# A change to a kernel

A Trainium2 kernel in raw Bass for eight cores. Each change is traced through the code before it is run; then its result is given, and at the end why.

## The inputs

From the reference program:

~~~python
D_MODEL = 1024
BATCH = 8
SEQ = 4096
DEPTH = 2
GMLP_WIDTH = D_MODEL
GMLP_GROUPS = 8
GMLP_GROUP_DIM = GMLP_WIDTH // GMLP_GROUPS
CHUNK = 128
LRU_WIDTH = D_MODEL
LRU_HEADS = 8
LRU_HEAD_DIM = LRU_WIDTH // LRU_HEADS
CONV_WIDTH = 4
CONV_LEFT = 1
LRU_C = 8.0
N_DIRS = 2
D_FF = -(-8 * D_MODEL // (3 * 256)) * 256
N_IN = 2 * GMLP_WIDTH + 2 * LRU_WIDTH + 2 * D_MODEL
EPS = 1e-6
kernel_name = "hybrid_gmlp_rglru_encoder"
def setup_inputs(seed: int = 0) -> dict:
    key = jax.random.key(seed)
    ks = jax.random.split(key, 24)
    f32 = jnp.float32
    nrm = lambda k, shape, s: jax.random.normal(k, shape, f32) * s
    L = DEPTH
    x = jax.random.normal(ks[0], (BATCH, SEQ, D_MODEL), f32)
    norm1_g = 1.0 + nrm(ks[1], (L, D_MODEL), 0.05)
    w_in = nrm(ks[2], (L, D_MODEL, N_IN), D_MODEL ** -0.5)
    gmlp_ln_g = 1.0 + nrm(ks[3], (L, GMLP_WIDTH), 0.05)
    gmlp_ln_b = nrm(ks[4], (L, GMLP_WIDTH), 0.05)
    gmlp_w_s = nrm(ks[5], (L, GMLP_GROUPS, CHUNK, CHUNK), CHUNK ** -0.5)
    gmlp_b_s = 1.0 + nrm(ks[6], (L, GMLP_GROUPS, CHUNK), 0.1)
    conv_w = nrm(ks[7], (L, CONV_WIDTH, LRU_WIDTH), CONV_WIDTH ** -0.5)
    conv_b = nrm(ks[8], (L, LRU_WIDTH), 0.02)
    lru_w_r = nrm(ks[9], (L, N_DIRS, LRU_HEADS, LRU_HEAD_DIM, LRU_HEAD_DIM), LRU_HEAD_DIM ** -0.5)
    lru_b_r = nrm(ks[10], (L, N_DIRS, LRU_WIDTH), 0.02)
    lru_w_i = nrm(ks[11], (L, N_DIRS, LRU_HEADS, LRU_HEAD_DIM, LRU_HEAD_DIM), LRU_HEAD_DIM ** -0.5)
    lru_b_i = nrm(ks[12], (L, N_DIRS, LRU_WIDTH), 0.02)
    a_c = jax.random.uniform(ks[13], (L, N_DIRS, LRU_WIDTH), f32, 0.9, 0.999)
    a0 = a_c ** (1.0 / LRU_C)
    lru_lambda = jnp.log(a0) - jnp.log1p(-a0)
    w_out = nrm(ks[14], (L, D_MODEL, D_MODEL), D_MODEL ** -0.5)
    norm2_g = 1.0 + nrm(ks[15], (L, D_MODEL), 0.05)
    w_ffn_in = nrm(ks[16], (L, D_MODEL, 2 * D_FF), D_MODEL ** -0.5)
    w_ffn_out = nrm(ks[17], (L, D_FF, D_MODEL), D_FF ** -0.5)
    final_g = 1.0 + nrm(ks[18], (D_MODEL,), 0.05)
    return {"x": x, "norm1_g": norm1_g, "w_in": w_in, "gmlp_ln_g": gmlp_ln_g,
            "gmlp_ln_b": gmlp_ln_b, "gmlp_w_s": gmlp_w_s, "gmlp_b_s": gmlp_b_s,
            "conv_w": conv_w, "conv_b": conv_b, "lru_w_r": lru_w_r, "lru_b_r": lru_b_r,
            "lru_w_i": lru_w_i, "lru_b_i": lru_b_i, "lru_lambda": lru_lambda,
            "w_out": w_out, "norm2_g": norm2_g, "w_ffn_in": w_ffn_in,
            "w_ffn_out": w_ffn_out, "final_g": final_g}
~~~

## The kernel

This version passes the check below. Parts that the changes do not touch are left out, as marked.

~~~python
import contextlib
import numpy as np
import concourse.bass as bass
import concourse.mybir as mybir
from concourse.bass_utils import run_bass_kernel_spmd
F32 = mybir.dt.float32
BF16 = mybir.dt.bfloat16
AF = mybir.ActivationFunctionType
ALU = mybir.AluOpType
D = 1024
S = 4096
DEPTH = 2
KC = 8
# ... lines 14 to 16 left out
TT = 512
NT = S // TT
NS = TT // 128
EPS = 1e-6
N_CORES = 8
K = 1024
LO = 16512
HI = 229344
# ... lines 25 to 30 stand in the diff
        self.at = {}
        self.end = 0.0
    def pe(self, *tokens):
        for t in tokens:
            self.at[t] = self.end
            self.items.append((self.end, len(self.items), t))
            self.end += 1.0
    def put(self, at, *tokens):
        for t in tokens:
            self.at[t] = at
            self.items.append((at, len(self.items), t))
            if t[0] == "N":
                self.items.append((at + NORM_LAG, len(self.items), ("NM",) + t[1:]))
    def nudge(self, table):
        count = {}
        for i, (p, n, t) in enumerate(self.items):
            k = count[t[0]] = count.get(t[0], -1) + 1
            if t[0] in table and k < len(table[t[0]]):
                self.items[i] = (p + table[t[0]][k], n, t)
        return self
    def order(self):
        return [t for _, _, t in sorted(self.items)]
class Once:
    def __init__(self, e):
        self.e = e
        self.seen = {}
    def wait_ge(self, sem, v):
        if self.seen.get(sem, 0) < v:
            self.seen[sem] = v
            self.e.wait_ge(sem, v)
def turns(tokens, size):
    slot, prev = {}, {}
    for i, t in enumerate(tokens):
        slot[t] = i % size
# ... lines 65 to 70 stand in the diff
NUDGE_C = {
}
def plan_first():
    s = Steps()
    s.put(-9.0, ("INIT",), ("X", 0, 0), ("G1",), ("X", 0, 1), ("X", 0, 2), ("X", 0, 3), ("X", 1, 0))
    s.put(-8.9, ("VT", 0), ("BS", 0), ("WSN", 0, 0), ("WSN", 0, 1))
    for i in range(4):
        s.put(-8.0, ("WRES", "wzx", i))
    s.put(-7.0, ("N", "A", 0, 0))
    s.put(-6.9, ("WG", 0, 0, 0), ("WG", 0, 0, 1))
    s.put(-6.0, ("N", "A", 0, 1))
    s.put(-5.9, ("WRES", "wv", 0), ("WRES", "wv", 1))
    for t in range(NS):
        s.pe(("T", "A", 0, t))
        if t < 2:
            s.put(s.end - 1.5, ("N", "A", 0, t + 2))
            s.put(s.end - 0.9, ("WRES", "wu", t), ("WRES", "wga", t))
        if t == 2:
            s.put(s.end - 1.5, ("N", "A", 1, 0))
            s.put(s.end - 0.9, ("WRES", "wu", 2), ("WRES", "wga", 2), ("WRES", "wu", 3), ("WRES", "wga", 3))
    s.pe(("XE", 0), ("CON", 0, 0))
    s.put(s.end - 2.5, ("X", 1, 1))
    for c in range(KC):
        if c % 2 == 0:
            s.pe(("HALO", c // 2))
        s.pe(("ZX", 0, 0, c))
        s.put(s.end - 0.7, ("CV", 0, 0, c))
    s.put(s.end - 0.6, ("HD", 0))
    for c in range(KC):
        s.put(s.end - 0.5, ("CX", 0, 0, c))
        if c % 4 == 3:
            s.put(s.end - 0.4, ("XCST", 0, 0, c // 4))
    return s
def conv_at(s, t):
    _, l, j, c = t
    p = s.at[t]
    s.put(p + 0.3, ("CV", l, j, c))
    if l == 0:
        s.put(p + 0.35, ("CX", l, j, c))
    if c % 4 == 3:
# ... lines 111 to 117 stand in the diff
        for nb in range(2):
# ... lines 119 to 142 stand in the diff
    for t, p in sorted(at.items(), key=lambda x: x[1]):
        s.put(p, t)
    s.end = 52.0
    for c in range(KC):
        p = at[r + (c,)]
        s.put(p - 1.6, ("XCB",) + r[1:] + (c,))
        s.put(p + 0.6, ("IBX",) + r[1:] + (c,))
        s.put(max(at["GA", 0, j, c], at["U", 0, j, c]) + 0.2, ("UG", 0, j, c))
# ... lines 151 to 203 stand in the diff
    q = p + step * KC
    for h in range(2):
        s.put(q + step * h, ("SQ",) + r + (h,))
    for h in range(2):
        s.put(q + step * (2 + h), ("SQRT",) + r + (h,))
    for c in range(KC):
        s.put(q + step * (3 + c / 4), ("SC",) + r + (c,))
        if c % 4 == 3 and st:
            s.put(q + step * (4 + c / 4) + 0.6, ("HST",) + r + (c // 4,))
    s.put(q + step * 7, ("CAR",) + r)
# ... lines 214 to 220 left out
    for nb in range(2):
# ... lines 222 to 232 left out
def plan_f(i):
# ... lines 234 to 241 left out
    def vproj(b):
        for nb in range(2):
            s.pe(("V", 1, ja, b, nb))
        s.put(s.end - 0.6, ("VA", 1, ja, b))
        s.put(s.end + 0.2, ("VN", 1, ja, b))
    def gates(r, c, ibx=0.4):
        s.pe(("R",) + r + (c,))
# ... lines 249 to 264 stand in the diff
        if b < 2:
            s.put(s.end + 1.0, ("N", "2", 0, j, b))
    if ja is not None:
        for b in range(2):
            vproj(b)
# ... lines 270 to 309 left out
    elif ja is not None:
        rf = (1, 0, 0)
# ... lines 312 to 432 left out
def plan_c(j):
# ... lines 434 to 438 left out
        for nb in range(2):
# ... lines 440 to 444 left out
    def gates(r, c):
        return ("R",) + r + (c,)
# ... lines 447 to 538 left out
    with stack:
        _build(nc, stack)
    return nc
def _dram(nc, name, shape, dt, kind):
# ... lines 543 to 549 stand in the diff
    n = 0
    for s in stages:
        for p, _, t in s.items:
            items.append((base + p, n, t))
            n += 1
        base += s.end
# ... lines 556 to 575 left out
def stream_plan(order):
# ... lines 577 to 593 left out
            first_of.setdefault(n, t)
    ring = {}
    for n, t in first_of.items():
        at_turn = t[0] in ("ZX", "V", "U", "GA") and t[2] == 0
# ... lines 598 to 604 stand in the diff
        free[8 + k] = ("U", 0, 7, 2 * k + 1)
# ... lines 606 to 612 stand in the diff
        if r == 2 and seen[2] == 0:
            for m in range(4):
                free[7 + m] = ("MG", 1, 0, 2 * m + 1)
        seen[r] += 1
        slot[n], frees[n] = k, free[k]
        free[k] = ends[n]
# ... lines 619 to 627 left out
def _build(nc, stack):
# ... lines 629 to 646 left out
    GB = scratch("GB", [NT, 128, KC, TT], F32)
# ... lines 648 to 660 left out
    def TR(name, n, shape, dt, addr, pitch=None):
        sz = (4 if dt == F32 else 2) * int(np.prod(shape[1:]))
        pitch = pitch or (sz + 31) // 32 * 32
        return [T(f"{name}{i}", shape, dt, addr + i * pitch) for i in range(n)]
# ... lines 665 to 669 left out
    A_W = A_XCB + 6 * K
    QX, FFA, HVA = 64 * K, A_W, A_W + 22 * K + 128
# ... lines 672 to 723 left out
    tmp0 = TR("tmp0", 2, [128, TT], F32, Q + 20 * K) + [T("tmp0c", [128, TT], F32, A_W + 12 * K)]
    wr = TR("wr", 11, [128, 2048], BF16, 0) + [T("wra", [128, 2048], BF16, A_W + 8 * K), T("wrb", [128, 2048], BF16, A_W + 30 * K + 128)]
    xr4 = TR("xr", 4, [128, D], F32, 48 * K)
    xr5 = [T(f"xr3{i}", [128, D], F32, a) for i, a in enumerate([QX + 26 * K, 48 * K, 52 * K, 56 * K, 60 * K])]
    g2 = T("g2", [128, D], F32, QX)
    gN = T("gN", [128, D], F32, QX + 4 * K)
# ... lines 730 to 741 stand in the diff
    vn1 = TR("vn1", NS, [128, D], BF16, HVA)
    guth1 = TR("guth1", 7, [128, TT], F32, FFA + 8 * K)
    ff = TR("ff", FC, [128, TT], BF16, FFA)
    sg0 = TR("sg", 2, [128, TT], F32, A_ZB)
# ... lines 746 to 761 left out
    def banks():
        rings = {"main": [0, MAIN], "gate": [MAIN, GATE], "t": [7, 1]}
        got, before, held = {}, {}, {}
# ... lines 765 to 797 left out
    def sem(name):
        if name not in sems:
            sems[name] = stack.enter_context(nc.semaphore(name))
        return sems[name]
    n_of = number_of = lambda t: number[t]
# ... lines 803 to 808 stand in the diff
            recs.append(t[1:4])
    rec_before = {r: recs[k - 1] if k else None for k, r in enumerate(recs)}
    small = [r for r in recs if not (r[0] == 0 and r[1] == 0) and r != (1, 0, 0)]
# ... lines 812 to 845 left out
    bg_slot, bg_prev = turns([t for t in of_l(1, "G", "B") if t[2] > 0], 5)
    lh_slot, lh_prev, lh_no = {}, {}, {}
    for l in range(2):
# ... lines 849 to 856 stand in the diff
        a, b = turns(of_l(l, "XR"), (4, 5)[l])
        xr_slot.update(a)
        xr_prev.update(b)
# ... lines 860 to 863 left out
    for t in order:
# ... lines 865 to 881 left out
        elif k == "XLST":
            tally(f"xst{xr_slot['XR', 0, t[1], t[2]]}", t)
        elif k == "OUT":
            tally(f"xst{xr_slot['XR', 1, t[1], t[2]]}", t)
        elif k == "XML":
# ... lines 887 to 893 stand in the diff
        elif k == "G1":
            tally("vgN", t)
        elif k == "BS":
# ... lines 897 to 902 left out
    landed = lambda t: (sem(dma_no[t][0]), dma_no[t][1])
# ... lines 904 to 978 left out
            return sem("d_GM"), 2 * n - 1
        if k == "OP":
            return sem("d_OP"), n
# ... lines 982 to 1002 left out
    of_tile = lambda j: after(order, *[(k, 0, j, c) for k in ("ZX", "U", "GA", "G", "B") for c in range(KC)])
# ... lines 1004 to 1012 left out
    def pe(e):
        q = Once(e)
        def free(t, part=0):
# ... lines 1016 to 1052 left out
        for t in order:
# ... lines 1054 to 1062 left out
                ins.then_inc(sem("pe_T"), 1)
# ... lines 1064 to 1095 left out
            elif k == "V":
                _, l, j, b, nb = t
                free(t)
                h, lo = normed(t)
                if l == 0:
                    q.wait_ge(*cast_done(("WRES", "wv", nb)))
# ... lines 1102 to 1108 left out
            elif k == "R":
                r, c = t[1:4], t[4]
                q.wait_ge(sem("a_XCB"), n_of(("XCB",) + t[1:]))
                for i in range(2):
                    q.wait_ge(*cast_done(("WG",) + r[:2] + (i,)))
# ... lines 1114 to 1116 left out
            elif k == "GM":
                _, l, j, c = t
                q.wait_ge(sem("d_VN"), n_of(("VN", l, j, NS - 1)))
# ... lines 1120 to 1126 left out
            elif k == "OP":
                _, l, j, b, nb = t
                free(t)
# ... lines 1130 to 1136 stand in the diff
                a = streamed(t)
                for i in range(2):
                    free(t, i)
                    project(t, P(t, i), a[i], t[3] % 2 * 128, sem("pe_FI"))
            elif k == "FO":
                _, l, j, nb, i, b = t
# ... lines 1143 to 1150 left out
            elif k == "CON":
# ... lines 1152 to 1154 left out
                if n == 0:
                    q.wait_ge(sem("p_INIT"), 4)
                    q.wait_ge(*landed(("VT", l)))
                    e.transpose(out=P(t, 0, 0, 104), in_=vt[l][0:104, :], identity=ident_f[0:104, 0:104]).then_inc(sem("pe_CON"), 1)
                elif n % 2:
                    q.wait_ge(*landed(("WSN", l, h)))
# ... lines 1161 to 1189 left out
    stored0 = {}
    for t in only("YAST", "GBST"):
        if t[1] == 0:
            stored0[gt_slot[({"YAST": "U", "GBST": "G"}[t[0]],) + t[1:]]] = landed(t)
    def act(e):
        q = Once(e)
        def slot_free(t):
            before = gt_prev[t]
# ... lines 1198 to 1203 stand in the diff
                q.wait_ge(*landed(("GBST",) + before[1:]))
            elif before[0] == "B":
                q.wait_ge(sem("d_MB"), n_of(("MB",) + before[1:]))
            else:
                q.wait_ge(sem("d_GM"), 2 * n_of(("GM",) + before[1:]))
# ... lines 1209 to 1211 left out
        for t in order:
            k = t[0]
            if k == "N":
                if t[1] == "A":
                    q.wait_ge(*landed(("X",) + t[2:]))
                    if junk_prev.get(t) is not None:
                        q.wait_ge(sem("a_N"), n_of(junk_prev[t]))
                else:
                    if t[1] == "2":
                        q.wait_ge(sem("d_OP"), n_of(("OP",) + t[2:] + (1,)))
                    else:
                        l = 0 if t[1] == "1" else 1
                        q.wait_ge(sem("d_FD"), n_of(("FD", l, t[2], 1, t[3])))
                    before = hb_prev[t]
                    if before is None:
                        q.wait_ge(*made(last_use[NT - 1]))
                        q.wait_ge(sem("a_N"), n_of(("N", "A", NT - 1, NS - 1)))
                    elif before[1] != "F":
                        q.wait_ge(sem("pe_T"), n_of(("T",) + before[1:]))
# ... lines 1231 to 1235 left out
            elif k == "T":
# ... lines 1237 to 1240 left out
                elif t[1] == "1":
# ... lines 1242 to 1244 left out
                    else:
                        q.wait_ge(sem("pe_GA"), upto(("GA", 1, j + 1)))
                        q.wait_ge(*landed(("HTST", 1, j + 1)))
# ... lines 1248 to 1253 left out
                else:
                    dst = hT1
                    q.wait_ge(sem("pe_B"), upto(("B", 1, 0)))
                    if t[3] == 0:
                        q.wait_ge(*landed(("HTST", 1, 0)))
# ... lines 1259 to 1264 left out
            elif k == "ZX":
# ... lines 1266 to 1271 left out
                if l == 0:
                    half = 2 * j + c // 4 - 3
                    if half >= 0:
                        q.wait_ge(sem("d_SC"), 2 * n_of(("SC", 0, 0, half // 2, half % 2 * 4 + c % 4)) - 1)
                else:
                    q.wait_ge(sem("d_SC"), 2 * n_of(("SC",) + xm8_before[1, 1, j] + (c,)) - 1)
# ... lines 1278 to 1310 left out
                    q.wait_ge(sem("d_SC"), 2 * n_of(("SC",) + before + (c,)))
# ... lines 1312 to 1319 left out
                        q.wait_ge(sem("d_MG"), 3 * n_of(("MG", before[0], before[2], c)) - 2)
# ... lines 1321 to 1343 left out
            elif k == "V":
                _, l, j, b, nb = t
# ... lines 1346 to 1348 left out
                    q.wait_ge(sem("d_VN"), n_of(("VN",) + vg_prev[va][1:]))
# ... lines 1350 to 1365 left out
                        q.wait_ge(sem("d_VN"), n_of(("VN", 1, 0, NS - 1)))
                    else:
                        q.wait_ge(*yast_last[0, n - 4])
                        q.wait_ge(sem("d_GM"), 2 * upto(("GM", 1, 0)))
                    if k == "B" and c >= 3:
                        q.wait_ge(sem("d_MB"), n_of(("MB", 1, 0, c - 3)))
# ... lines 1372 to 1374 left out
                        q.wait_ge(sem("d_GM"), 2 * upto(("GM", 1, 0)))
                    else:
                        if before[0] == "G":
                            q.wait_ge(sem("d_MG"), 3 * n_of(("MG",) + before[1:]) - 1)
                        else:
                            q.wait_ge(sem("d_MB"), n_of(("MB",) + before[1:]))
# ... lines 1381 to 1389 left out
                    q.wait_ge(sem("d_SC"), 2 * upto(("SC", 0, 0, NT - 1)))
# ... lines 1391 to 1405 left out
    def gate_of(t):
        k, l, j, c = t
        if l == 0:
            return (res0 if k in ("U", "G") else tmp0)[gt_slot[t]]
        if k in ("U", "GA"):
            return guth1[gt_slot[t]]
        if j == 0:
            return gu8[c] if k == "G" else th3[c % 3]
        return bg3[bg_slot[t]]
# ... lines 1415 to 1418 left out
    def dve(e):
        q = Once(e)
        for t in order:
# ... lines 1422 to 1479 left out
                    e.scalar_tensor_tensor(out=x[:, 3 - i:TT], in0=P(("ZX", l, j, c), 0, 0, TT - 3 + i), scalar=colsl[0][:, i * 8 + c:i * 8 + c + 1],
                                           in1=x[:, 3 - i:TT], op0=ALU.mult, op1=ALU.add).then_inc(sem("d_CV"), 1)
# ... lines 1482 to 1512 left out
            elif k == "SC":
# ... lines 1514 to 1519 left out
                e.tensor_mul(out=i[:, c, :], in0=i[:, c, :], in1=xm_of(r, c)).then_inc(sem("d_SC"), 1)
                if not rec_first[r]:
                    q.wait_ge(sem("d_CAR"), n_of(("CAR", r[0], r[1], r[2] - 1 if r[1] == 0 else r[2] + 1)))
                q.wait_ge(sem("d_SC"), 2 * n - 1)
                e.tensor_tensor_scan(out=rv(i), data0=rv(ra), data1=rv(i), initial=0.0 if rec_first[r] else car[r[:2]][:, c:c + 1],
                                     op0=ALU.mult, op1=ALU.add).then_inc(sem("d_SC"), 1)
            elif k == "CAR":
                r = t[1:4]
                col = TT - 1 if r[1] == 0 else 0
                q.wait_ge(sem("d_SC"), 2 * upto(("SC",) + r))
                e.tensor_copy(out=car[r[:2]].rearrange("p (c o) -> p c o", o=1), in_=ib_of(r)[:, :, col:col + 1]).then_inc(sem("d_CAR"), 1)
            elif k == "V":
                _, l, j, b, nb = t
# ... lines 1533 to 1536 left out
                e.bn_stats(out=st[vg_slot[va]][:, nb, :],
                           in_=(vg0, vg1)[l][vg_slot[va]][:, nb * 512:(nb + 1) * 512]).then_inc(sem("d_V"), 1)
            elif k == "VA":
                q.wait_ge(sem("d_V"), max(n_of(("V",) + t[1:] + (nb,)) for nb in range(2)))
                e.bn_aggr(out=mv[mv_slot[t]], in_=st[vg_slot[t]]).then_inc(sem("d_VA"), 1)
            elif k == "VN":
# ... lines 1543 to 1545 left out
                if l == 0 and j > 0:
                    q.wait_ge(sem("pe_GM"), upto(("GM", 0, j - 1)))
                elif l == 1 and j < NT - 1:
                    q.wait_ge(sem("pe_GM"), upto(("GM", 1, j + 1)))
                e.tensor_scalar(out=(vn0, vn1)[l][b], in0=(vg0, vg1)[l][vg_slot[va]], scalar1=mv[mv_slot[va]][:, 0:1],
                                scalar2=lr[mv_slot[va]], op0=ALU.subtract, op1=ALU.mult).then_inc(sem("d_VN"), 1)
            elif k == "UG":
                _, l, j, c = t
                gu, th = [gate_of((a, l, j, c)) for a in ("U", "GA")]
                q.wait_ge(sem("a_U"), n_of(("U", l, j, c)))
                q.wait_ge(sem("a_GA"), n_of(("GA", l, j, c)))
                e.scalar_tensor_tensor(out=gu, in0=th, scalar=1.0, in1=gu, op0=ALU.add, op1=ALU.mult).then_inc(sem("d_UG"), 1)
            elif k == "GM":
                _, l, j, c = t
                gu, th = [gate_of((a, l, j, c)) for a in ("U", "GA")]
                q.wait_ge(sem("d_CON"), 29 * l + (23 if c < 4 else 29))
                q.wait_ge(*made(t))
                q.wait_ge(sem("d_UG"), n_of(("UG", l, j, c)))
                e.scalar_tensor_tensor(
                    out=th.rearrange("p (s q) -> p s q", s=NS), in0=P(t).rearrange("p (s q) -> p s q", s=NS),
                    scalar=colsl[l][:, 88 + c:89 + c], in1=BS[l][:, c:c + 1, :].to_broadcast([128, NS, 128]),
                    op0=ALU.mult, op1=ALU.add).then_inc(sem("d_GM"), 1)
                q.wait_ge(sem("d_GM"), 2 * n - 1)
                e.tensor_mul(out=gu, in0=gu, in1=th).then_inc(sem("d_GM"), 1)
            elif k == "MB":
                _, l, j, c = t
                gu, th = gate_of(("G", l, j, c)), gate_of(("B", l, j, c))
                q.wait_ge(sem("a_G"), n_of(("G", l, j, c)))
                q.wait_ge(sem("a_B"), n_of(("B", l, j, c)))
                e.scalar_tensor_tensor(out=gu, in0=th, scalar=1.0, in1=gu, op0=ALU.add, op1=ALU.mult).then_inc(sem("d_MB"), 1)
            elif k == "MG":
# ... lines 1577 to 1596 stand in the diff
                elif l == 0 and j < NT - 1:
                    q.wait_ge(sem("pe_OP"), n_of(("OP", 0, j + 1, NS - 1, 1)))
# ... lines 1599 to 1609 stand in the diff
                xt = (xr4, xr5)[l][xr_slot["XR", l, j, b]][:, nb * 512:(nb + 1) * 512]
                q.wait_ge(*landed(("XR", l, j, b)))
                q.wait_ge(*made(t))
                e.scalar_tensor_tensor(out=xt, in0=P(t), scalar=0.5, in1=xt, op0=ALU.mult, op1=ALU.add).then_inc(sem("d_OP"), 1)
            elif k == "FI":
# ... lines 1615 to 1617 left out
                if n == 1:
                    q.wait_ge(sem("d_VN"), n_of(("VN", 0, NT - 1, NS - 1)))
                    q.wait_ge(sem("d_CX"), upto(("CX", 0, NT - 1)))
# ... lines 1621 to 1627 left out
            elif k == "FD":
                _, l, j, nb, b = t
                xt = (xr4, xr5)[l][xr_slot["XR", l, j, b]][:, nb * 512:(nb + 1) * 512]
                q.wait_ge(sem("pe_FO"), n_of(("FO", l, j, nb, 5, b)))
                q.wait_ge(sem("d_OP"), n_of(("OP", l, j, b, nb)))
# ... lines 1633 to 1678 left out
            elif k == "L":
# ... lines 1680 to 1708 left out
                else:
# ... lines 1710 to 1713 left out
                    q.wait_ge(sem("d_CAR"), n_of(("CAR", 1, 1, 0)))
# ... lines 1715 to 1717 left out
    def pool(e):
# ... lines 1719 to 1723 left out
        def slot(key):
# ... lines 1725 to 1729 left out
        for t in order:
            k = t[0]
            if k == "INIT":
# ... lines 1733 to 1739 left out
                for h in range(2):
                    e.memset(ones[0][h], 1.0)
                q.wait_ge(sem("p_INIT"), 3)
                e.tensor_copy(out=ident_b, in_=ident_f).then_inc(sem("p_INIT"), 1)
            elif k == "ONES":
                q.wait_ge(sem("d_GM"), 2 * upto(("GM", 0, NT - 1)))
                q.wait_ge(sem("pe_OP"), n_of(("OP", 0, NT - 1, NS - 1, 1)))
                e.memset(ones[1][0], 1.0).then_inc(sem("p_ONES"), 1)
            elif k == "HZ0":
                q.wait_ge(sem("d_HD"), 5 * n_of(("HD", NT - 1)))
                e.memset(hz[1], 0.0).then_inc(sem("p_HZ0"), 1)
            elif k == "XZ":
                q.wait_ge(sem("pe_ZX"), upto(("ZX", 0, NT - 3)))
                e.memset(hTt[t[1] % 2][:, :, TT:TT + 2], 0.0).then_inc(sem("p_XZ"), 1)
            elif k == "N":
# ... lines 1755 to 1759 left out
            elif k == "VA":
                n = n_of(t)
                q.wait_ge(sem("d_VA"), n)
                if mv_prev[t] is not None:
                    q.wait_ge(sem("d_VN"), n_of(("VN",) + mv_prev[t][1:]))
# ... lines 1765 to 1771 left out
            elif k == "WG":
                l, d, i = t[1:]
                if (l, d) == (0, 1):
                    q.wait_ge(sem("d_N"), n_of(("N", "A", NT - 1, NS - 1)))
                elif (l, d) == (1, 1):
                    q.wait_ge(sem("pe_R"), 2 * upto(("R", 0, 0, NT - 1)))
                    q.wait_ge(sem("d_GM"), 2 * upto(("GM", 0, NT - 1)))
                    for a in range(5):
                        q.wait_ge(*stored0[a])
                elif (l, d) == (1, 0):
                    q.wait_ge(sem("pe_R"), 2 * upto(("R", 0, 1, 0)))
# ... lines 1783 to 1792 left out
    def sp(e):
        q = Once(e)
        def move(dst, src, t):
            e.dma_start(out=dst, in_=src).then_inc(landed(t)[0], 16)
        for t in order:
            k = t[0]
            if k == "X":
# ... lines 1800 to 1802 left out
                if before is not None:
                    q.wait_ge(sem("pe_T"), n_of(("T",) + before[1:]))
                    if before[3] == 0:
                        q.wait_ge(sem("pe_XE"), n_of(("XE", before[2] - 1)))
# ... lines 1807 to 1809 left out
            elif k == "GVEC":
                if t == ("GVEC", "g2", 0):
                    q.wait_ge(sem("d_GM"), 2 * upto(("GM", 0, NT - 1)))
                    move(g2, W["norm2_g"][0:1, :].partition_broadcast(128), t)
                elif t == ("GVEC", "gN", 1):
                    q.wait_ge(sem("pe_GM"), upto(("GM", 0, NT - 1)))
                    q.wait_ge(sem("pe_R"), 2 * upto(("R", 0, 0, NT - 1)))
                    move(gN, W["norm1_g"][1:2, :].partition_broadcast(128), t)
                elif t == ("GVEC", "g2", 1):
                    q.wait_ge(sem("d_N"), n_of(("N", "2", 0, 0, NS - 1)))
                    move(g2, W["norm2_g"][1:2, :].partition_broadcast(128), t)
                else:
                    q.wait_ge(sem("d_N"), n_of(("N", "1", 0, NS - 1)))
                    move(gN, W["final_g"].rearrange("(o d) -> o d", o=1).partition_broadcast(128), t)
            elif k == "VT":
                l = t[1]
                if l == 1:
                    q.wait_ge(sem("d_GM"), 2 * upto(("GM", 0, NT - 1)))
                    q.wait_ge(sem("pe_OP"), n_of(("OP", 0, NT - 1, NS - 1, 1)))
                for base, n, src in (
                    (0, 32, W["conv_w"][l].rearrange("k (c p) -> (k c) p", p=128)),
                    (32, 8, W["conv_b"][l].rearrange("(c p) -> c p", p=128)),
                    (40, 16, W["lru_b_r"][l].rearrange("d (c p) -> (d c) p", p=128)),
                    (56, 16, W["lru_b_i"][l].rearrange("d (c p) -> (d c) p", p=128)),
                    (72, 16, W["lru_lambda"][l].rearrange("d (c p) -> (d c) p", p=128)),
# ... lines 1835 to 1858 left out
            elif k == "HST":
                l, d, j, h = t[1:]
                q.wait_ge(sem("d_SC"), 2 * upto(("SC", l, d, j), h))
                dst = HF[j, :, 4 * h:4 * h + 4, :] if l == 0 else HB1[:, 4 * h:4 * h + 4, (j + 1) * TT:(j + 2) * TT]
                move(dst, ib[:, 4 * h:4 * h + 4, :], t)
            elif k == "YAST":
                _, l, j, c = t
                q.wait_ge(sem("d_GM"), 2 * n_of(("GM", l, j, c)))
                move(YA[j, :, c, :], gate_of(("U", l, j, c)), t)
            elif k == "GBST":
                _, l, j, c = t
                q.wait_ge(sem("d_MB"), n_of(("MB", l, j, c)))
# ... lines 1871 to 1875 left out
            elif k == "OUT":
                _, j, b = t
                q.wait_ge(sem("d_N"), n_of(("N", "F", j, b)))
                move(out[j * TT + b * 128:j * TT + (b + 1) * 128, :], xr5[xr_slot["XR", 1, j, b]], t)
            elif k == "XML":
                l, d, j, h = t[1:]
                r = (l, d, j)
                if r == (0, 1, NT - 1):
                    q.wait_ge(sem("d_SC"), 2 * (upto(("SC", 0, 0, NT - 2)) if h == 0 else upto(("SC", 0, 0, NT - 1), 0)))
                elif r == (1, 0, 0):
                    for b in range(2 * h, 2 * h + 2):
                        q.wait_ge(sem("d_N"), n_of(("N", "1", 0, b)))
                        q.wait_ge(*landed(("XLST", 0, b)))
                else:
                    q.wait_ge(sem("d_SC"), 2 * upto(("SC",) + xm8_before[r], h))
                if l == 0:
                    q.wait_ge(*landed(("XCST", 0, j, h)))
                    move(xm_group(r, h), XC[j, :, 4 * h:4 * h + 4, :], t)
                else:
                    q.wait_ge(*landed(("XCST", 1, j, h)))
                    q.wait_ge(*(landed(("XCST", 1, j - 1, h)) if j else (sem("lst0"), 16)))
                    move(xm_group(r, h), XC1[:, 4 * h:4 * h + 4, (j + 1) * TT - 1:(j + 2) * TT - 1], t)
            elif k == "LH":
                _, l, j, c = t
                n = n_of(t)
                s = lh_slot[t]
# ... lines 1902 to 1909 stand in the diff
                    q.wait_ge(sem("d_MG"), 3 * upto(("MG", 0, 0)))
                    q.wait_ge(sem("pe_GM"), upto(("GM", 1, 0)))
                if l == 0:
                    q.wait_ge(*landed(("HST", 0, 0, j, c // 4)))
                    src = HF[j, :, c, :]
                else:
                    q.wait_ge(*landed(("HST", 1, 1, j, c // 4)))
# ... lines 1917 to 1925 stand in the diff
                _, l, j, b = t
                before = xr_prev[t]
                if l == 0:
                    if before is None:
                        q.wait_ge(sem("pe_GA"), n_of(("GA", 0, NT - 1, 2 * xr_slot[t] + 1)))
                    else:
                        q.wait_ge(sem("d_N"), n_of(("N", "1") + before[2:]))
                        q.wait_ge(*landed(("XLST",) + before[2:]))
                    move(xr4[xr_slot[t]], x_in[j * TT + b * 128:j * TT + (b + 1) * 128, :], t)
                else:
                    if before is None:
                        q.wait_ge(sem("d_CV"), 3 * upto(("CV", 1, 0)))
                        q.wait_ge(sem("d_SC"), 2 * upto(("SC", 1, 0, 0)))
                    else:
                        q.wait_ge(*landed(("OUT",) + before[2:]))
                    q.wait_ge(*landed(("XLST", j, b)))
                    move(xr5[xr_slot[t]], XL[j, :, b, :], t)
            elif k == "HL":
# ... lines 1944 to 1946 left out
                else:
                    q.wait_ge(sem("pe_B"), upto(("B", 1, j - 1)))
                q.wait_ge(*landed(("HTST", l, j)))
                move(hTa, HT[j], t)
            elif k == "W":
                n = t[1]
                before = wfree[n]
                if before[0] == "MG":
                    q.wait_ge(sem("d_CAR"), n_of(("CAR", 1, 0, 0)))
                    q.wait_ge(sem("d_MG"), 3 * n_of(before))
# ... lines 1957 to 1988 left out
~~~

## The check

Each version is built for the chip and then run in the instruction-level simulator with its race detector on. The run must end, and the outputs must be finite and agree with the reference within bounds. A version can fail by a data race, a semaphore race, a deadlock, NaN or inf, wrong values, a read of memory that it has not written, or a refusal by the build. The simulator fills memory that was never written with NaN and refuses most reads of bytes that still belong to an earlier tile.

## Change 1, to the kernel above

~~~diff
--- before.py
+++ after.py
@@ -25,6 +25,7 @@
 NCAST = 24
 MAIN, GATE = 5, 2
 NORM_LAG = 1.3
+DIRECT = 4
 class Steps:
     def __init__(self):
         self.items = []
@@ -65,6 +66,8 @@
         prev[t] = tokens[i - size] if i >= size else None
     return slot, prev
 NUDGE_A = {
+}
+NUDGE_L = {
 }
 NUDGE_F = {
 }
@@ -111,7 +114,6 @@
         s.put(p + 3.2, ("XCST", l, j, c // 4))
 def plan_a(j):
     s = Steps()
-    last = j == NT - 1
     r = ("R", 0, 0, j)
     at = {}
     for b in range(NS):
@@ -119,24 +121,16 @@
             at["V", 0, j, b, nb] = 2.0 * b + nb
     for c in range(KC):
         at[r + (c,)] = 1.8 * c + 2.6
-        if last:
-            at["GA", 0, j, c] = 9.0 + 5.0 * c
-            at["U", 0, j, c] = 9.1 + 5.0 * c
-            at["GM", 0, j, c] = 9.4 + 5.0 * c
-            at["G", 0, j, c] = 11.0 + 5.0 * (c // 2 * 2) + c % 2 * 0.1
-            at["B", 0, j, c] = 16.0 + 5.0 * (c // 2 * 2) + c % 2 * 0.1
-        else:
-            at["GA", 0, j, c] = 16.0 + 4.5 * c
-            at["U", 0, j, c] = 17.0 + 4.5 * c
-            at["GM", 0, j, c] = 17.6 + 4.5 * c
-            at["G", 0, j, c] = 10.0 + 9.0 * (c // 2) + c % 2 * 0.5 + 8.0 * (j == 0)
-            at["B", 0, j, c] = 14.0 + 9.0 * (c // 2) + c % 2 * 0.5 + 8.0 * (j == 0)
-            at["ZX", 0, j + 1, c] = 12.0 + 4.4 * c
-    if not last:
-        for b in range(NS):
-            at["T", "A", j + 1, b] = 0.6 + 3.0 * b
-        if j + 2 < NT:
-            at["XE", j + 1] = 10.9
+        at["GA", 0, j, c] = 16.0 + 4.5 * c
+        at["U", 0, j, c] = 17.0 + 4.5 * c
+        at["GM", 0, j, c] = 17.6 + 4.5 * c
+        at["G", 0, j, c] = 10.0 + 9.0 * (c // 2) + c % 2 * 0.5 if j else 44.0 + 2.0 * c
+        at["B", 0, j, c] = 14.0 + 9.0 * (c // 2) + c % 2 * 0.5 if j else 46.0 + 2.0 * c
+        at["ZX", 0, j + 1, c] = 12.0 + 4.4 * c
+    for b in range(NS):
+        at["T", "A", j + 1, b] = 0.6 + 3.0 * b
+    if j + 2 < NT:
+        at["XE", j + 1] = 10.9
     if j == 0:
         for n in range(1, 5):
             at["CON", 0, n] = 9.1 + 0.2 * n
@@ -151,53 +145,104 @@
         s.put(at["GM", 0, j, c] + 1.8, ("YAST", 0, j, c))
         s.put(at["B", 0, j, c] + 0.9, ("MB", 0, j, c))
         s.put(at["B", 0, j, c] + 1.8, ("GBST", 0, j, c))
-        if not last:
-            conv_at(s, ("ZX", 0, j + 1, c))
-    if not last:
-        s.put(11.5, ("HD", j + 1))
-    q = 17.0 if not last else 16.0
+        conv_at(s, ("ZX", 0, j + 1, c))
+    s.put(11.5, ("HD", j + 1))
     for c in range(KC):
-        s.put(q + 0.2 * c, ("EXP",) + r[1:] + (c,))
-        s.put(q + 6.0 + (3.6 if not last else 1.5) * c, ("SC",) + r[1:] + (c,))
+        s.put(17.0 + 0.2 * c, ("EXP",) + r[1:] + (c,))
+        s.put(23.0 + 3.6 * c, ("SC",) + r[1:] + (c,))
     for h in range(2):
-        s.put(q + 2.0 + 0.1 * h, ("SQ",) + r[1:] + (h,))
-        s.put(q + 3.5 + 0.1 * h, ("SQRT",) + r[1:] + (h,))
-        s.put(q + 7.5 + (3.6 if not last else 1.5) * (4 * h + 3), ("HST", 0, 0, j, h))
-    s.put(q + 6.2 + (3.6 if not last else 1.5) * 7, ("CAR",) + r[1:])
+        s.put(19.0 + 0.1 * h, ("SQ",) + r[1:] + (h,))
+        s.put(20.5 + 0.1 * h, ("SQRT",) + r[1:] + (h,))
+        s.put(24.5 + 3.6 * (4 * h + 3), ("HST", 0, 0, j, h))
+    s.put(23.2 + 3.6 * 7, ("CAR",) + r[1:])
     for b in range(NS):
         s.put(2.0 * b + 1.4, ("VA", 0, j, b))
         s.put(2.0 * b + 2.4, ("VN", 0, j, b))
-    if not last:
-        for b in range(1, NS):
-            s.put(0.6 + 3.0 * b - 3.0, ("N", "A", j + 1, b))
-        s.put(0.6 + 0.5, ("X", j + 1, 2))
-        s.put(0.6 + 3.5, ("X", j + 1, 3))
-        if j + 2 < NT:
-            s.put(7.9, ("N", "A", j + 2, 0))
-            s.put(0.6 + 6.5, ("X", j + 2, 0))
-            s.put(12.5, ("X", j + 2, 1))
-        else:
-            s.put(7.9, ("XZ", j + 1))
+    for b in range(1, NS):
+        s.put(0.6 + 3.0 * b - 3.0, ("N", "A", j + 1, b))
+    s.put(1.1, ("X", j + 1, 2))
+    s.put(4.1, ("X", j + 1, 3))
+    if j + 2 < NT:
+        s.put(7.9, ("N", "A", j + 2, 0))
+        s.put(7.1, ("X", j + 2, 0))
+        s.put(12.5, ("X", j + 2, 1))
+    else:
+        s.put(7.9, ("XZ", j + 1))
     if j == 0:
         s.put(0.4, ("CAST", 8, "P", 0, 0))
+    else:
+        for b in range(NS):
+            s.put(2.0 * b + 0.9, ("CAST", 1, "V", j, b))
+        for c in (1, 3, 5, 6):
+            s.put(at["U", 0, j, c] + 0.9, ("CAST", 1, "U", j, c))
+    return s.nudge(NUDGE_A) if j > 0 else s
+def plan_last():
+    s = Steps()
+    j = NT - 1
+    rf, rb = (0, 0, j), (0, 1, j)
+    def vproj(b):
+        s.pe(("V", 0, j, b, 0), ("V", 0, j, b, 1))
+        s.put(s.end - 0.6, ("VA", 0, j, b))
+        s.put(s.end + 1.4, ("VN", 0, j, b))
+        s.put(s.end - 0.5, ("CAST", 1, "V", j, b))
+    def gates(r, c, before):
+        s.pe(("R",) + r + (c,))
+        s.put(s.end - before, ("XCB",) + r + (c,))
+        s.put(s.end - 0.4, ("IBX",) + r + (c,))
+    def gm(c):
+        s.pe(("GA", 0, j, c), ("U", 0, j, c))
+        s.put(s.end - 0.5, ("UG", 0, j, c))
+        s.pe(("GM", 0, j, c))
+        if c < DIRECT:
+            s.put(s.end + 1.0, ("YAST", 0, j, c))
+    def gb(c):
+        s.pe(("G", 0, j, c), ("B", 0, j, c))
+        s.put(s.end - 0.1, ("MB", 0, j, c))
+        if c < DIRECT:
+            s.put(s.end + 0.8, ("GBST", 0, j, c))
+    for c in range(KC):
+        gates(rf, c, 2.6)
+        if c % 2:
+            vproj(c // 2)
+    p = s.end - 1.0
+    for c in range(KC):
+        s.put(p + 0.1 * c, ("EXP",) + rf + (c,))
+    for h in range(2):
+        s.put(p + 1.0 + 0.1 * h, ("SQ",) + rf + (h,))
+        s.put(p + 1.2 + 0.1 * h, ("SQRT",) + rf + (h,))
+        s.put(p + 6.2 + 5.0 * h, ("HST",) + rf + (h,))
+    for c in range(KC):
+        s.put(p + 2.0 + 1.2 * c, ("SC",) + rf + (c,))
+    s.put(p + 11.8, ("CAR",) + rf)
+    s.put(0.0, ("XML",) + rb + (0,))
+    s.put(p + 6.1, ("XML",) + rb + (1,))
+    s.put(0.1, ("WG", 0, 1, 0), ("WG", 0, 1, 1))
+    for c in range(4):
+        gm(c)
+        gb(c)
+    for c in range(KC):
+        gates(rb, c, 2.6)
+        if c % 2:
+            gm(4 + c // 2)
+    p = s.end - 1.0
+    for c in range(KC):
+        s.put(p + 0.1 * c, ("EXP",) + rb + (c,))
+    for h in range(2):
+        s.put(p + 1.0 + 0.1 * h, ("SQ",) + rb + (h,))
+        s.put(p + 1.2 + 0.1 * h, ("SQRT",) + rb + (h,))
+    for c in range(KC):
+        s.put(p + 3.0 + 0.8 * c, ("SC",) + rb + (c,))
+        s.put(p + 3.4 + 0.8 * c + 0.8 * (c >= DIRECT), ("MG", 0, j, c))
+        s.put(p - 1.0 + 0.1 * c if c < 2 else s.at["MG", 0, j, c - 2] + 0.05, ("LH", 0, j, c))
+    s.put(p + 9.5, ("CAR",) + rb)
+    for c in range(4, KC):
+        gb(c)
+    for c in (1, 3, 5):
+        s.put(s.at["U", 0, j, c] + 0.9, ("CAST", 1, "U", j, c))
+    s.put(s.end - 2.5, ("GVEC", "g2", 0))
     for b in range(NS):
-        s.put(2.0 * b + 0.9, ("CAST", 1, "V", j, b))
-    for c in (1, 4, 6):
-        s.put(at["U", 0, j, c] + 0.9, ("CAST", 1, "U", j, c))
-    return s.nudge(NUDGE_A) if j > 0 else s
-def plan_turn():
-    s = Steps()
-    r = (0, 1, NT - 1)
-    for h in range(2):
-        s.put(0.0, ("XML",) + r + (h,))
-    s.put(0.1, ("WG", 0, 1, 0), ("WG", 0, 1, 1))
-    for c in range(KC):
-        s.put(c + 0.1, ("XCB",) + r + (c,))
-        s.put(c + 0.2, ("R",) + r + (c,))
-        s.put(c + 0.6, ("IBX",) + r + (c,))
-    tail(s, r, 8.0, 0.0)
-    s.end = 12.0
-    return s
+        s.put(s.end - 2.0, ("XR", 0, j, b))
+    return s.nudge(NUDGE_L)
 def tail(s, r, p, step, st=None):
     for c in range(KC):
         s.put(p + step * c, ("EXP",) + r + (c,))
@@ -249,16 +294,6 @@
         s.put(s.end - 1.0 + ibx, ("IBX",) + r + (c,))
     def xcb(r, p, c):
         s.put(p, ("XCB",) + r + (c,))
-    if i == 0:
-        for c in range(2):
-            s.put(-3.0, ("LH", 0, j, c))
-        for c in range(KC):
-            s.put(0.1 * c - 0.95, ("MG", 0, j, c))
-            if c + 2 < KC:
-                s.put(0.1 * c - 0.9, ("LH", 0, j, c + 2))
-        for b in range(NS):
-            s.put(-2.0, ("XR", 0, j, b))
-        s.put(-2.5, ("GVEC", "g2", 0))
     def oproj(b):
         for nb in range(2):
             s.pe(("OP", 0, j, b, nb))
@@ -543,7 +578,7 @@
     return nc.dram_tensor(name, list(shape), dt, kind=kind).ap()
 PE_KINDS = ("T", "XE", "HALO", "ZX", "R", "V", "U", "GA", "GM", "G", "B", "OP", "FI", "FO", "CON", "LONE")
 def whole_order():
-    stages = [plan_first()] + [plan_a(j) for j in range(NT)] + [plan_turn()]
+    stages = [plan_first()] + [plan_a(j) for j in range(NT - 1)] + [plan_last()]
     stages += [plan_f(i) for i in range(NT + 1)] + [plan_c(j) for j in range(NT)]
     items = []
     base = 0.0
@@ -598,7 +633,7 @@
         end_turn = t[0] in ("G", "B") and t[1] == 1 and t[2] == 0
         in_first = t[0] in ("G", "B") and t[1] == 0
         ring[n] = 3 if in_first else 1 if at_turn or end_turn else 2 if t[1] == 1 and t[0] not in ("ZX", "V", "U", "GA") else 0
-    free = {0: ("ZX", 0, 7, 1), 1: ("ZX", 0, 7, 3), 2: ("ZX", 0, 7, 5), 3: ("ZX", 0, 7, 7)}
+    free = {0: ("OP", 0, 7, 3, 1), 1: ("OP", 0, 7, 3, 1), 2: ("ZX", 0, 7, 5), 3: ("ZX", 0, 7, 7)}
     for k in range(4):
         free[4 + k] = ("V", 0, 7, 3, k // 2)
     for k in range(3):
@@ -606,7 +641,7 @@
     for k in range(2):
         free[11 + k] = ("ZX", 0, 0, 7)
     slot, frees = {}, {}
-    seen = {0: 0, 1: 0, 2: 0, 3: 0}
+    seen = {0: 2, 1: 0, 2: 0, 3: 0}
     for n in range(len(chunks)):
         r = ring[n]
         k = 11 + seen[3] % 2 if r == 3 else seen[r] % (7 if r == 1 else 11)
@@ -730,12 +765,14 @@
     hf0 = TR("hf0", 2, [128, TT], F32, HVA)
     ya0 = TR("ya0", 2, [128, TT], F32, HVA + 4 * K)
     gb0 = TR("gb0", 2, [128, TT], F32, HVA + 8 * K)
+    gb7 = TR("gb7", 2, [128, TT], F32, FFA)
     hf1 = TR("hf1", 3, [128, TT], F32, HVA)
     ya1 = TR("ya1", 3, [128, TT], F32, HVA + 6 * K)
     bg3 = TR("bg3", 5, [128, TT], F32, QX + 8 * K)
     gu8 = TR("gu8", 8, [128, TT], F32, FFA)
     th3 = TR("th3", 3, [128, TT], F32, FFA + 16 * K)
     mT0 = TR("mT", 8, [128, TT], BF16, A_CON)
+    mT7 = TR("mT7", 8, [128, TT], BF16, 0)
     mT3 = TR("mT3", 8, [128, TT], BF16, QX + 18 * K)
     zb1 = TR("zb1", 2, [128, TT + 3], F32, A_ZB)
     vg1 = TR("vg1", 2, [128, D], F32, FFA)
@@ -803,6 +840,8 @@
     upto = lambda t, h=None: max(number[t + (c,)] for c in (range(KC) if h is None else range(4 * h, 4 * h + 4)))
     only = lambda *kinds: [t for t in order if t[0] in kinds]
     of_l = lambda l, *kinds: [t for t in order if t[0] in kinds and t[1] == l]
+    held = lambda t: t[1:3] == (0, NT - 1) and t[3] >= DIRECT
+    mT_of = lambda l, j: mT3 if l else mT7 if j == NT - 1 else mT0
     recs = []
     for t in only("R"):
         if t[1:4] not in recs:
@@ -849,8 +888,11 @@
         a, b = turns(of_l(l, "LH"), (2, 3)[l])
         lh_slot.update(a)
         lh_prev.update(b)
+    hl_no = {}
     for t in only("LH"):
-        lh_no[t] = 16 * sum(lh_slot[a] == lh_slot[t] for a in only("LH") if number_of(a) <= number_of(t))
+        before = [a for a in only("LH") if number_of(a) <= number_of(t) and lh_slot[a] == lh_slot[t]]
+        hl_no[t] = 16 * len(before)
+        lh_no[t] = 16 * sum(not held(a) for a in before)
     sg_slot, sg_prev = turns(only("FI"), 2)
     xr_slot, xr_prev = {}, {}
     for l in range(2):
@@ -887,7 +929,7 @@
             tally(f"xml{t[4]}", t)
         elif k == "HL":
             tally("hl", t)
-        elif k == "LH" and t[1] == 0:
+        elif k == "LH" and t[1] == 0 and not held(t):
             tally(f"gb{lh_slot[t]}", t)
         elif k == "GVEC":
             tally("v" + t[1], t)
@@ -1130,7 +1172,7 @@
                 a = streamed(t)
                 for i in range(KC):
                     q.wait_ge(sem("d_MG"), 3 * n_of(("MG", l, j, i)))
-                    m = (mT0, mT3)[l][i]
+                    m = mT_of(l, j)[i]
                     ins = e.matmul(P(t), lhsT=m[:, b * 128:(b + 1) * 128], rhs=a[i // 4][:, i % 4, :], start=i == 0, stop=i == KC - 1)
                 ins.then_inc(sem("pe_OP"), 1)
             elif k == "FI":
@@ -1198,6 +1240,8 @@
             if before is None:
                 if t[1] == 0:
                     q.wait_ge(sem("d_CON"), 29)
+            elif before[0] in ("U", "G") and held(before):
+                q.wait_ge(sem("d_MG"), 3 * n_of(("MG",) + before[1:]))
             elif before[0] == "U":
                 q.wait_ge(*landed(("YAST",) + before[1:]))
             elif before[0] == "G":
@@ -1577,20 +1621,26 @@
                 _, l, j, c = t
                 lh = ("LH", l, j, c)
                 slot = lh_slot[lh]
-                h, y, m = (hf0, hf1)[l][slot], (ya0, ya1)[l][slot], (mT0, mT3)[l][c]
+                h, y, m = (hf0, hf1)[l][slot], (ya0, ya1)[l][slot], mT_of(l, j)[c]
                 hrec = (0, 1, j) if l == 0 else (1, 0, j)
-                q.wait_ge(sem(f"hf{slot}"), lh_no[lh])
+                q.wait_ge(sem(f"hf{slot}"), hl_no[lh])
                 q.wait_ge(sem("d_SC"), 2 * n_of(("SC",) + hrec + (c,)))
                 e.tensor_add(out=h, in0=h, in1=ib_of(hrec)[:, c, :]).then_inc(sem("d_MG"), 1)
-                if l == 0:
-                    q.wait_ge(*landed(lh))
-                    gu = gb0[slot]
-                else:
+                if l == 1:
                     q.wait_ge(sem("d_MB"), n_of(("MB", l, j, c)))
                     gu = gate_of(("G", l, j, c))
+                elif held(lh):
+                    q.wait_ge(sem("d_MB"), n_of(("MB", l, j, c)))
+                    gu = gate_of(("G", l, j, c))
+                    y = gate_of(("U", l, j, c))
+                    q.wait_ge(sem("d_GM"), 2 * n_of(("GM", l, j, c)))
+                else:
+                    q.wait_ge(*landed(lh))
+                    gu = (gb7 if j == NT - 1 else gb0)[slot]
                 q.wait_ge(sem("d_MG"), 3 * n - 2)
                 e.tensor_mul(out=h, in0=h, in1=gu).then_inc(sem("d_MG"), 1)
-                q.wait_ge(sem(f"ya{slot}"), lh_no[lh])
+                if not held(lh):
+                    q.wait_ge(sem(f"ya{slot}"), lh_no[lh])
                 q.wait_ge(sem("d_MG"), 3 * n - 1)
                 if l == 1 and j > 0:
                     q.wait_ge(sem("pe_OP"), n_of(("OP", 1, j - 1, NS - 1, 1)))
@@ -1599,11 +1649,7 @@
                     q.wait_ge(sem("d_CON"), 58)
                     q.wait_ge(sem("pe_CON"), n_of(("CON", 1, 4)))
                 elif l == 0:
-                    q.wait_ge(sem("d_GM"), 2 * upto(("GM", 0, NT - 1)))
-                    q.wait_ge(sem("d_MB"), upto(("MB", 0, NT - 1)))
-                    q.wait_ge(sem("d_SC"), 2 * upto(("SC", 0, 0, NT - 1)))
-                    for a in range(5):
-                        q.wait_ge(*stored0[a])
+                    q.wait_ge(sem("pe_ZX"), upto(("ZX", 0, NT - 1)))
                 e.tensor_add(out=m, in0=y, in1=h).then_inc(sem("d_MG"), 1)
             elif k == "OP":
                 _, l, j, b, nb = t
@@ -1902,8 +1948,10 @@
                 if lh_prev[t] is not None:
                     q.wait_ge(sem("d_MG"), 3 * n_of(("MG",) + lh_prev[t][1:]))
                 elif l == 0:
+                    q.wait_ge(sem("pe_T"), n_of(("T", "A", NT - 1, NS - 1)))
+                    q.wait_ge(sem("d_VN"), n_of(("VN", 0, NT - 1, NS - 1)))
+                if (l, j, c) == (0, NT - 2, 0):
                     q.wait_ge(*made(last_use[NT - 1]))
-                    q.wait_ge(sem("pe_T"), n_of(("T", "A", NT - 1, NS - 1)))
                 if l == 0 and j + 2 < NT:
                     q.wait_ge(sem("pe_GM"), upto(("GM", 1, j + 2)))
                 elif l == 1:
@@ -1917,9 +1965,11 @@
                     q.wait_ge(*(landed(("HST", 1, 1, j - 1, c // 4)) if j else (sem("lst1"), 16)))
                     src = HB1[:, c, (j + 1) * TT - 1:(j + 2) * TT - 1]
                 e.dma_start(out=(hf0, hf1)[l][s], in_=src).then_inc(sem(f"hf{s}"), 16)
+                if held(t):
+                    continue
                 if l == 0:
                     q.wait_ge(*landed(("GBST", l, j, c)))
-                    move(gb0[s], GB[j, :, c, :], t)
+                    move((gb7 if j == NT - 1 else gb0)[s], GB[j, :, c, :], t)
                 q.wait_ge(*landed(("YAST", l, j, c)))
                 e.dma_start(out=(ya0, ya1)[l][s], in_=YA[j, :, c, :]).then_inc(sem(f"ya{s}"), 16)
             elif k == "XR":
~~~

### Trace

1. Hunks in diff order.
- `DIRECT = 4` and `NUDGE_L` are new; both nudge tables print empty.
- `plan_a` loses its `last` arms; G and B of tile 0 move to `44.0 + 2.0 * c` and `46.0 + 2.0 * c`. CAST tokens are regrouped.
- `plan_last` replaces `plan_a(7)` and `plan_turn`. It interleaves rf = (0,0,7), rb = (0,1,7), the gates and MG; YAST and GBST exist only for c < 4.
- `plan_f(0)` loses its LH, MG, XR and g2 prologue.
- Weight ring 0: slots 0 and 1 become free at `("OP", 0, 7, 3, 1)`, and the ring starts at slot 2.
- `gb7` at FFA and `mT7` at byte 0 are new; `held`, `mT_of`, `hl_no` and a filtered `lh_no` are new.
- ACT `slot_free` waits d_MG for held slots. DVE MG reads held U and G directly, and its first-write waits become pe_ZX. SP LH gets new first waits and skips two loads when held.

2. `mT7` covers 8 tiles of 1 KiB, bytes 0 to 8191, which are wr0 and wr1 (4 KiB each). The old free table released slots 0 and 1 at ZX(0,7,1) and ZX(0,7,3). MG now waits `pe_ZX` up to ZX(0,7), which covers both. The next weight load into either slot waits OP(0,7,3,1), after the last matmul that reads mT7. Closed by the new `free` entries.

3. Semaphore counts for LH. Slots alternate over two. For tile 7, c = 0, 2, 4, 6 fall on slot 0: hf0 counts 16, 32, 48, 64 through `hl_no`. ya0 and gb0 count only c = 0 and 2: 16, 32. LH(0,6,0) then has hl 80 and lh 48. A held LH runs `continue` before the gb and ya loads, and the tally has `not held(t)`. The counts agree.

4. MG for a held c: does it read gu before it is complete? It waits d_MB for MB(c) and `2 * n_of(("GM", l, j, c))`, and MG's product and final add carry 3n-2 and 3n-1 waits. All the operands are SBUF tiles. Closed for the reads.

5. Reuse of res0 by the last G tokens. Order of the tail: U0 G0 U1 G1 U2 G2 U3 G3 U4 U5 U6 U7 G4 G5 G6 G7. Relative to rb's p, MB5 is at 4.9, MB6 at 6.9, MB7 at 8.9 and MG4 at 7.4. With 5 or 6 slots, G5 or G6 would wait MG4 while its own MB stands ahead of MG4 on DVE, a cycle; with 7 or more there is none. The size of res0 is left out, so this stays open.

6. gb7 lies at A_W to A_W+4K and hf0/ya0 at HVA to HVA+8K. The first LH waits T(A,7,3) and VN(0,7,3). What phase A holds there is left out. gb0 at HVA+8K is `wrb` (A_W+30K+128), and LH(0,6,0) waits `last_use[NT - 1]`, which covers the last G/B stream. That part closes.

7. Now the moved G and B of tile 0. The conditional covers the whole sum: for j = 0, G(c) is at 44 + 2c and B(c) at 46 + 2c. First trip: G0 44, B0 46. Middle: G4 52, B4 54. Last: G7 58, B7 60. `s.end = 52.0`, and `whole_order` does `base += s.end`, so 52 is position 0 of plan_a(1). G5 to G7 and B4 to B7 therefore fall clearly inside the next stage, B7 at its position 8.0. Before the change G7 was at 10 + 27 + 0.5 + 8 = 45.5 and B7 at 49.5, both within stage 0.

8. What does stage 1 do before position 8? `at["T", "A", j + 1, b] = 0.6 + 3.0 * b` with j = 1 gives T(A,2,0) at 0.6, T(A,2,1) at 3.6, T(A,2,2) at 6.6 and T(A,2,3) at 9.6. These transposes make the hT of tile 2.

9. Do tiles 0 and 2 share a buffer? The memset for XZ writes `hTt[t[1] % 2]` for tile 7 and waits ZX(0, NT - 3), that is tile 5, the tile two before. So layer 0 keeps two hT buffers by parity: tiles 0 and 2 use buffer 0. `of_tile` names users of a tile's hT: `("ZX", "U", "GA", "G", "B")`, so G and B of tile 0 read buffer 0. Their weights stream through slots 11 and 12, but the activation is this hT.

10. Which order is enforced? ACT's `elif k == "T":` branch picks the destination; its lines for kind "A" are left out. `last_use` is used elsewhere as `made(last_use[NT - 1])`, evidently built from `of_tile`. For tile 0 the last of those tokens in the new order is B(0,0,7). If the copy of T(A,2,0) waits that, it waits for a PE instruction at position 8.0, while the copy stands at 0.6 in ACT's stream.

11. Can PE reach B7 meanwhile? PE walks `order`. T(A,2,1) at 3.6 writes the transpose bank, and `"t": [7, 1]` gives that ring one bank, so it must wait for the copy of T(A,2,0) out of it. PE stops at 3.6, before B6 at 58 (position 6) and B7 at 60 (position 8). ACT stops at 0.6 waiting for B7. The Trainium skill calls ACT's queue strict FIFO and says MATMULs start and complete in program order, so neither can pass its blocked instruction. ACT also evacuates G and B, so even a free transpose bank would soon leave the five "main" banks full.

12. Could the nudges move it back? `NUDGE_A` is empty and is not applied for j = 0. Could the copy lack the wait on G and B? Then the copy at 0.6 would overwrite buffer 0 while PE still reads it for B7, an unordered write and read. Either way tile 0's G and B cannot survive in that position; the printed `of_tile` points to a wait. For other j the order holds: for j = 1, G7 is at 37.5 and B7 at 41.5, and U7 at 48.5, all below 52.

13. Stream slots for the shifted tokens: G01 at 44 takes slot 11, B01 at 46 slot 12, G23 at 48 follows G1 (46), B23 at 50 follows B1 (48). The weight ring itself has no cycle, so this part closes.

14. Remaining places. WG(1,1) still waits GM, R and stored0, none of which covers MG's direct reads of the held slots; its queue position is left out. CAST tokens total 8 + 6·8 + 7 = 63 against 8 + 8·7 = 64 before; the handler is left out.

15. Ranking. The cycle of steps 7 to 11 occurs in the second stage, on every schedule, long before any of plan_last. A race in its place would need the hT wait to omit G and B, which `of_tile` contradicts. The res0 cycle and the WG question come later. The forecast is a deadlock between ACT's copy of T(A,2,0) and PE's B(0,0,7).

Verdict before the run: it deadlocks (chance of passing: 12 in 100).

### Result

The version deadlocked.

~~~text
DeadlockException: Deadlock detected!
simulate(): machine quiescent with 5 timeline(s) still parked — deadlock:
  Core 0: ACT waits for PE, PE waits for ACT.
  Core 0: ACT is stuck at I-22372 (EventSemaphore, just before kernel.py:1305): pe_B (Sem154) is 5 and must be >= 8. PE I-1108 (Matmult, kernel.py:1093) would add 1, but comes 32 instructions after I-1076, where PE is stuck; 122 more instructions would add to it.
  Core 0: PE is stuck at I-1076 (EventSemaphore, just before kernel.py:1157): a_XCB (Sem127) is 8 and must be >= 9. ACT I-22382 (TensorCopy, kernel.py:1348) would add 1, but comes 10 instructions after I-22372, where ACT is stuck; 247 more instructions would add to it.
  Core 0: PL is stuck at I-37994 (EventSemaphore, just before kernel.py:1767): a_N (Sem181) is 9 and must be >= 10. ACT I-22378 (Activation, kernel.py:1278) would add 1, but comes 6 instructions after I-22372, where ACT is stuck; 150 more instructions would add to it.
  Core 0: SP is stuck at I-39462 (EventSemaphore, just before kernel.py:1842): d_MB (Sem199) is 4 and must be >= 5. DVE I-29397 (TensorScalarPtr, kernel.py:1619) would add 1, but comes 13 instructions after I-29384, where DVE is stuck; 123 more instructions would add to it.
  Core 0: DVE is stuck at I-29384 (EventSemaphore, just before kernel.py:1581): a_V (Sem133) is 9 and must be >= 10. ACT I-22380 (Activation, kernel.py:1255) would add 1, but comes 8 instructions after I-22372, where ACT is stuck; 118 more instructions would add to it.
~~~

## Trying a fix

Steps 7 to 10 found it: ACT's hT copy needs `pe_B` 8 and has 5, because tile 0's B5 to B7 moved past 52. PE stops sooner than step 11 says: R(0,0,1,0) at 2.6, before B5 at 4.0, needs `a_XCB` 9. Tile 0's G and B must end inside stage 0.

~~~diff
--- before.py
+++ after.py
@@ -125,6 +125,6 @@
         at["U", 0, j, c] = 17.0 + 4.5 * c
         at["GM", 0, j, c] = 17.6 + 4.5 * c
-        at["G", 0, j, c] = 10.0 + 9.0 * (c // 2) + c % 2 * 0.5 if j else 44.0 + 2.0 * c
-        at["B", 0, j, c] = 14.0 + 9.0 * (c // 2) + c % 2 * 0.5 if j else 46.0 + 2.0 * c
+        at["G", 0, j, c] = 10.0 + 9.0 * (c // 2) + c % 2 * 0.5 + 8.0 * (j == 0)
+        at["B", 0, j, c] = 14.0 + 9.0 * (c // 2) + c % 2 * 0.5 + 8.0 * (j == 0)
         at["ZX", 0, j + 1, c] = 12.0 + 4.4 * c
     for b in range(NS):
~~~

G7 of tile 0 returns to 45.5 and B7 to 49.5, before the copy of T(A,2,0) at 52.6, so PE raises `pe_B` to 8 first. Tile 0 regains the positions that passed; only its later CAST tokens differ. The first fault hid all of `plan_last`: a cycle over the slots of res0, a reuse of held slots without a wait on MG, or the smaller CAST total may show now, so the odds are near even. Chance of passing: 57 in 100.

The patched version deadlocked.

~~~text
DeadlockException: Deadlock detected!
simulate(): machine quiescent with 5 timeline(s) still parked — deadlock:
  Core 0: DVE waits for ACT, ACT waits for DVE.
  Core 0: DVE is stuck at I-31238 (EventSemaphore, just before kernel.py:1619): a_G (Sem147) is 61 and must be >= 62. ACT I-24168 (Activation, kernel.py:1255) would add 1, but comes 2 instructions after I-24166, where ACT is stuck; 66 more instructions would add to it.
  Core 0: ACT is stuck at I-24166 (EventSemaphore, just before kernel.py:1255): d_MG (Sem160) is 6 and must be >= 15. DVE I-31243 (TensorTensor, kernel.py:1628) would add 1, but comes 5 instructions after I-31238, where DVE is stuck; 377 more instructions would add to it.
[cut]
~~~

### A second try, on top of the first

The first fault is gone; the cycle of step 5, which it hid, now shows. DVE's MB5 needs `a_G` 62, which is G(0,7,5). ACT holds that G for `d_MG` 15, three times five, MG(0,7,4). The last eight res0 tokens run U4 U5 U6 U7 G4 G5 G6 G7, so G5 following held U4 means five slots; G6 follows U5, and G7 follows U6. But `gb` puts MB5 at p + 4.9 and MG4 is at p + 7.4, a cycle set off by the new `plan_last`. Each MB from 5 on must follow the previous MG. MG7 at p + 9.8 and CAR also pass the stage's end, p + 9, where likely DVE's OP stands. `WG(1,1)` checks stores that held slots never make; it gets the MG count.

~~~diff
--- before.py
+++ after.py
@@ -198,5 +198,5 @@
     def gb(c):
         s.pe(("G", 0, j, c), ("B", 0, j, c))
-        s.put(s.end - 0.1, ("MB", 0, j, c))
+        s.put(s.at["MG", 0, j, c - 1] + 0.1 if c > DIRECT else s.end - 0.1, ("MB", 0, j, c))
         if c < DIRECT:
             s.put(s.end + 0.8, ("GBST", 0, j, c))
@@ -233,7 +233,7 @@
     for c in range(KC):
         s.put(p + 3.0 + 0.8 * c, ("SC",) + rb + (c,))
-        s.put(p + 3.4 + 0.8 * c + 0.8 * (c >= DIRECT), ("MG", 0, j, c))
+        s.put(p + 3.3 + 0.8 * c, ("MG", 0, j, c))
         s.put(p - 1.0 + 0.1 * c if c < 2 else s.at["MG", 0, j, c - 2] + 0.05, ("LH", 0, j, c))
-    s.put(p + 9.5, ("CAR",) + rb)
+    s.put(p + 8.95, ("CAR",) + rb)
     for c in range(4, KC):
         gb(c)
@@ -1821,4 +1821,5 @@
                     q.wait_ge(sem("d_N"), n_of(("N", "A", NT - 1, NS - 1)))
                 elif (l, d) == (1, 1):
+                    q.wait_ge(sem("d_MG"), 3 * upto(("MG", 0, NT - 1)))
                     q.wait_ge(sem("pe_R"), 2 * upto(("R", 0, 0, NT - 1)))
                     q.wait_ge(sem("d_GM"), 2 * upto(("GM", 0, NT - 1)))
~~~

DVE now runs MG4 6.5, MB5 6.6, MG5 7.3, MB6 7.4, MG6 8.1, MB7 8.2, MG7 8.9, CAR 8.95, all before the stage ends at 9. Each MB from 5 on finds the MG that frees its G's slot ahead, and each SC still precedes its MG. What remains is hidden: SP's weight loads standing before LH, the phase A buffers under hf0 and gb7, and the smaller CAST total. That keeps the odds near even. Chance of passing: 56 in 100.

The patched version passed the check.

The pass confirms the slot cycle. The patch cures both faults, but gives up tile 0's late G and B and the places of MB5, MB6 and MB7 ahead of MG4, MG5 and MG6. It was not run on a chip. The CAR, MG7 and WG(1,1) edits guess at left-out lines and were not tested alone. "checks stores that held slots never make": `stored0` names real stores, of those slots' earlier tokens.

## Why change 1 failed

The rule comes from code and messages: each engine runs its tokens in `order`, so a wait must not need an instruction placed behind one that itself waits for what follows the wait. Before the change, tile 0's last B stood ahead of the next stage's refill of its hT buffer.

The second fault breaks the same rule. A held slot is freed by its MG and not by a store, so on DVE that MG must stand ahead of the MB of the slot's next token. Before, stores freed every res0 slot that a later token reused, and tile 7's MGs stood behind all its MBs.

A chip would hang too (not run): the Trainium skill names unsatisfiable semaphore waits as a cause of hangs.

The trace in hindsight. Steps 7 to 10 decided the first deadlock. Step 11 is false in "PE stops at 3.6", as the first try says; its transpose bank and full "main" banks were guesses. Step 14's "CAST tokens total" 63 against 64 sums the second field; the printed tokens number 56 against 57, and the passing run shows no harm from it.

The first result settles step 12's doubt: the copy waits for B. Step 10 rested on a left-out wait. Step 5 left the size of res0 open and named the cycle that five slots would give; the second deadlock was that cycle, in its G5 form. `stored0[a]` over `range(5)` already made five likely. Step 14's question about WG(1,1) is not answered by the patched version, which adds a wait on MG there.

To carry over. When a change moves tokens past a stage's `s.end`, add the stage base and check every buffer-reuse wait at the start of the next stage against the moved instruction's new place in each engine's order. When a change makes a slot be freed by a later instruction, check that nothing ahead of that instruction on its engine needs the slot's next token.
